# A change to a kernel

A Trainium2 kernel in raw Bass. Each change is traced through the code before it is run; then its result is given, and at the end why.

## The inputs

From the reference program:

~~~python
D_MODEL = 1024
BATCH = 1
SEQ = 512
DEPTH = 2
MIX_WIDTH = D_MODEL
ATTN_WIDTH = MIX_WIDTH // 2
POOL_WIDTH = MIX_WIDTH - ATTN_WIDTH
HEAD_DIM = 64
N_HEADS = ATTN_WIDTH // HEAD_DIM
N_KV_HEADS = 2
GROUP = N_HEADS // N_KV_HEADS
KV_WIDTH = N_KV_HEADS * HEAD_DIM
WINDOW = 128
BLOCK = 128
ROT_DIM = HEAD_DIM // 4
ROPE_THETA = 500000.0
POOL_WINDOWS = (2, 4, 8, 16)
N_POOL_GROUPS = len(POOL_WINDOWS)
POOL_GROUP_WIDTH = POOL_WIDTH // N_POOL_GROUPS
IN_WIDTH = ATTN_WIDTH + 2 * KV_WIDTH + POOL_WIDTH
D_FF = ((int(np.ceil(8 * D_MODEL / 3)) + 255) // 256) * 256
N_MOD = 6
EPS = 1e-6
NEG_INF = -1e30
DEPTH_2 = 1
HG_HEADS = 8
HG_DK = 128
HG_DV = D_MODEL // HG_HEADS
HG_DIM_K = HG_HEADS * HG_DK
HG_DIM_V = HG_HEADS * HG_DV
RET_HEADS = 4
RET_DK = 256
RET_DV = 256
RET_DIM_K = RET_HEADS * RET_DK
RET_DIM_V = RET_HEADS * RET_DV
ROPE_BASE = 10000.0
MAX_POS_OFFSET = 4096
CHUNK = 64
N_GROUPS = 4
EXPERTS_PER_GROUP = 8
N_EXPERTS = N_GROUPS * EXPERTS_PER_GROUP
def setup_inputs(seed=0):
    out = dict(first_inputs(seed))
    for name, value in second_inputs(seed + 1).items():
        if name != "x":
            out[name + "_2"] = value
    return out
def setup_inputs(seed=0):
    import zlib
    import numpy as np
    out = dict(_drawn_inputs(seed))
    spreads = {}
    factors = {'sinks': 2.987, 'b_group_2': 4.411, 'b_router_2': 2.768}
    for name, (base, spread) in spreads.items():
        noise = np.random.default_rng([zlib.crc32(name.encode()), seed]).standard_normal(out[name].shape)
        drawn = base * np.exp(spread * noise) if base else spread * noise
        out[name] = __import__('jax').numpy.asarray(drawn.astype(out[name].dtype))
    for name, factor in factors.items():
        out[name] = (out[name] * factor).astype(out[name].dtype)
    return out
~~~

## The kernel

This version passes the check below. Parts that the changes do not touch are left out, as marked.

~~~python
from contextlib import ExitStack
import concourse.bass as bass
import concourse.mybir as mybir
import numpy as np
from concourse.alu_op_type import AluOpType as ALU
F32 = mybir.dt.float32
I32 = mybir.dt.int32
F32R = mybir.dt.float32r
ACT = mybir.ActivationFunctionType
AXX = mybir.AxisListType.X
P = 128
D = 1024
KD = D // P
S = 512
T = S // P
LAYERS = 2
HEADS, HD, KVH, GROUP = 8, 64, 2, 4
QKV = HEADS * HD + 2 * KVH * HD
POOL_G = 4
# ... lines 20 to 26 left out
RING = 4
SLOT = 4096
IN_WIDTHS = (428, 428, 424)
IN_UNITS = len(IN_WIDTHS)
IN_AT = [sum(IN_WIDTHS[:c]) for c in range(IN_UNITS)]
OUT_UNITS = 2
# ... lines 33 to 36 left out
MOD_PARTS = 4
MOD_W = 2048
PRE_MIX, PRE_FFN, GATES = 0, 1, 2
MOD_GROUPS = [(PRE_MIX, 0)]
for _l in range(LAYERS):
    MOD_GROUPS += [(GATES, _l), (PRE_FFN, _l)] + ([(PRE_MIX, _l + 1)] if _l + 1 < LAYERS else [])
def layer_units():
    units = [("mod", 0, j) for j in range(MOD_PARTS)]
    for l in range(LAYERS):
        units += [("in", l, j) for j in range(IN_UNITS)]
# ... lines 47 to 53 stand in the diff
UNITS = layer_units()
UNIT_AT = {u: n for n, u in enumerate(UNITS)}
HG = 8
RH, RDK = 4, 256
# ... lines 58 to 83 left out
def unit_freed(n):
    kind, l, j = UNITS[n]
    if kind == "mod":
# ... lines 87 to 93 stand in the diff
    k0, nk = DOWN_UNITS[j]
    return "mlp_lo", MLP_PIECES * l + GU_PIECES + k0 + nk
# ... lines 96 to 101 stand in the diff
class Chain:
    def __init__(self, eng, sem):
        self.eng, self.sem, self.n = eng, sem, 0
# ... lines 105 to 157 left out
def build(nc, A, K, out, stop=None):
    with ExitStack() as ctx:
        sems = {}
        def sem(name):
            if name not in sems:
                sems[name] = ctx.enter_context(nc.semaphore(name))
            return sems[name]
        arena_size = 53200
        arena_at = (nc.sbuf_base + 31) // 32 * 32
        arena = ctx.enter_context(nc.sbuf_tensor("arena", [P, arena_size], F32))
        top = [0]
        def view(memory, at, shape):
            names = "abcd"[:len(shape)]
            return memory[:, at:at + int(np.prod(shape))].rearrange(
                f"p ({' '.join(names)}) -> p {' '.join(names)}", **dict(zip(names[1:], shape[1:])))
        split_parts = {}
        def view_r(at, shape):
            n = int(np.prod(shape))
            if (at, n) not in split_parts:
                split_parts[at, n] = nc.alloc_sbuf_tensor_at(f"split_{at}_{n}", [P, n], F32R, offset=arena_at + 4 * at)
            return view(split_parts[at, n], 0, shape)
        def take(*shape):
            at = top[0]
# ... lines 181 to 186 left out
        def take_split(*shape):
            at = align()
            take(2, *shape)
            return view_r(at, (2, *shape))
        psum = ctx.enter_context(nc.psum_tensor("psum", [P, 8, 512], F32))
        def bank(b):
            return psum[:, b, :]
# ... lines 194 to 198 left out
        mixT = hT
        ident = take(P)
# ... lines 201 to 217 left out
        sink, pscale = take(LAYERS, HEADS), take(LAYERS, POOL_G)
        ccol, csil = take(KD), take(KD)
# ... lines 220 to 228 left out
        region = top[0]
# ... lines 230 to 241 left out
        mixer_top = top[0]
# ... lines 243 to 251 left out
        take(2 * max(IN_WIDTHS))
        def in_piece(l, c, q):
            w, n = IN_WIDTHS[c], UNIT_AT["in", l, c] % RING
            at = n * SLOT + 2 * w * q
            return view(arena, at, (2, w)), view_r(IN_HI_AT[q], (2, w)), view_r(at, (2, w))
# ... lines 257 to 260 left out
        hT_hi = [view_r(hT_at + h * 4 * S, (4, S)) for h in range(2)]
        act_pieces = [view_r(hT_at + 2 * S * b, (2, S)) for b in range(4)]
        def mlp_at(p):
# ... lines 264 to 269 stand in the diff
        o_hg_at = top[0]
        o_hgT = take(HG, S)
# ... lines 272 to 326 left out
        before = take(P)
# ... lines 328 to 380 left out
        def ret_piece(u):
            hi = view_r(x_at + u % 2 * 2 * PIECE, (KD, RDK))
# ... lines 383 to 395 left out
        def w13_half(pair, k, half):
            a1, a3 = W13_AT[pair]
            w = w13[pair][0][:, k, half * HALF:(half + 1) * HALF]
            return bass.AP(w.tensor, w.offset, [[arena_size, P], [a3 - a1, 2], [1, HALF]])
        xrow = view(arena, gsig_at, (2, 512))
        ysb = view(arena, ln1_at, (2, 512))
        xsT = view(arena, ln1_at + 2 * 512, (2, KD // 2, 2 * CAP))
        gated, mg = view(arena, masks_at, (2, HALF)), view(arena, masks_at + 2 * HALF, (2, HALF))
        mgT = view(arena, rope2_at, (2, 2, P))
# ... lines 405 to 408 left out
        ang2, sin_arg, cos_arg, ang2_tmp, pos2_f, pos2_i = (o_hgT[:, a] for a in range(6))
        ready = [sem(f"slot{i}_loaded") for i in range(RING)]
# ... lines 411 to 417 stand in the diff
        def rows_of(j):
            if j >= STATIC:
                return j
            q, b = BLOCKS[j]
            return ORDER[q] + min(max(ORDER[q] - FIXED, 0), WIDE) + b
# ... lines 423 to 432 stand in the diff
                slot, done = ring[n % RING], ready[n % RING]
                if kind == "mod":
                    what, at = MOD_GROUPS[l]
                    w = A["ada_w"][at].rearrange("(p k) n -> p k n", p=P)[:, 2 * j:2 * j + 2]
                    dst = slot.rearrange("p (k n) -> p k n", k=2)
                    if what == GATES:
                        for a, c in enumerate((2 * D, 5 * D)):
                            sp.dma_start(dst[:, :, a * D:(a + 1) * D], w[:, :, c:c + D]).then_inc(done, 16)
# ... lines 441 to 449 stand in the diff
                    dst = slot.rearrange("p (h k n) -> p h k n", h=2, k=KD)
                    for a, name in enumerate(("w_gate", "w_up")):
                        w = A[name][l].rearrange("(k p) n -> p k n", p=P)
                        sp.dma_start(dst[:, a], w[:, :, 256 * j:256 * j + 256]).then_inc(done, 16)
                else:
                    k0, nk = DOWN_UNITS[j]
                    w = A["w_down"][l].rearrange("(k p) n -> p k n", p=P)
                    sp.dma_start(slot[:, 0:nk * D].rearrange("p (k n) -> p k n", k=nk), w[:, k0:k0 + nk, :]).then_inc(done, 16)
            load(0)
            for i in range(T):
                sp.dma_start(x[:, i], A["x"].rearrange("b (t p) d -> p (b t) d", p=P)[:, i]).then_inc(sem(f"x{i}_in"), 16)
# ... lines 461 to 463 left out
            def pieces(n, width, srcs, wait):
                sp.wait_ge(*wait)
                dst = ring[n % RING][:, 0:KD * width * len(srcs)].rearrange("p (s k n) -> p s k n", k=KD, n=width)
                for a, src in enumerate(srcs):
                    sp.dma_start(dst[:, a], src).then_inc(ready[n % RING], 16)
# ... lines 469 to 473 left out
            def layer_end(s):
                name, count = unit_freed(len(UNITS) - RING + s)
                return sem(name), count
            hg_units(0, 0, (layer_end(0), layer_end(1)))
            hg_units(1, 1, (layer_end(2), layer_end(3)))
            for i in range(T):
                sp.wait_ge(sem("x_ready"), x_done(LAYERS - 1, 1, i))
                sp.dma_start(x_saved[i * P:(i + 1) * P, :], x[:, i]).then_inc(sem("x_kept"), 16)
# ... lines 482 to 506 left out
            for n in range(2):
                sp.wait_ge(sem("merge_mm"), 20 + 4 * n)
                sp.dma_start(ring[n].rearrange("p (k n) -> p k n", k=4), wo[:, 4 * n:4 * n + 4, :]).then_inc(ready[n], 16)
            sp.wait_ge(sem("merge_mm"), 32)
            for i in range(T):
                sp.dma_start(x[:, i], x_saved[i * P:(i + 1) * P, :]).then_inc(sem("x_kept"), 16)
            def expert_up(e, pair, waits):
                for a, name in enumerate(("w1_2", "w3_2")):
                    sp.wait_ge(*waits[a])
# ... lines 516 to 518 left out
            def expert_down(e, slot, wait):
                sp.wait_ge(*wait)
                sp.dma_start(w2s[slot], A["w2_2"][0, e].rearrange("(k p) n -> p k n", p=P)
                             ).then_inc(sem(f"down{slot}_loaded"), 16)
# ... lines 523 to 531 left out
            sp.wait_ge(sem("routing_dve"), TABLE)
# ... lines 533 to 537 left out
            with sp.Fori(0, turns) as i:
                e = sp.value_load(table_i[0:1, bass.ds(TAB_LOOP + i, 1)].bitcast(I32), min_val=0, max_val=EXPERTS - 1)
                sp.wait_ge(sem("up_free"), i + 1)
# ... lines 541 to 545 left out
                sp.wait_ge(sem("down_free"), i + 1)
# ... lines 547 to 550 left out
            sp.wait_ge(sem(f"y{1 - LOOP_PAR}_stored"), 16 * ((STATIC + 1) // 2))
            sp.wait_ge(sem(f"y{LOOP_PAR}_stored"), turns * 16 + 16 * LOOP_USES)
            y_tokens = y_rows.rearrange("(t h) n -> t (h n)", h=2)
            for i in range(T):
                for k in range(2):
                    sp.dma_start(yg[k][i], y_tokens[k * S + i * P:k * S + (i + 1) * P, :]).then_inc(sem(f"rows{i}_in"), 16)
            for i in range(T):
                sp.wait_ge(sem("x2_pool" if i < 2 else "x2_dve"), i % 2 + 1)
                sp.dma_start(out[0, i * P:(i + 1) * P, :], x[:, i]).then_inc(sem("out_done"), 16)
            sp.wait_ge(sem("out_done"), 16 * T)
# ... lines 561 to 568 left out
        def _(pool):
# ... lines 570 to 586 left out
            def root(src, dst, i, done, taken):
# ... lines 588 to 590 left out
                g.tensor_tensor(dst[:, i:i + 1], var[:, i:i + 1], half, ALU.pow).then_inc(done, 1)
# ... lines 592 to 631 left out
            for r in range(RH):
                if r >= 2:
                    pool.wait_ge(sem("rsc_ready"), 4 * (r - 1))
                pool.dma_start(strip[:, r % 2], K["decay"][r]).then_inc(sem(f"strip{r % 2}_in"), 16)
            pool.wait_ge(sem("merge_mm"), 32)
            for dst, name in ((ln_g[:, 0], "ln1_g_2"), (ln_b[:, 0], "ln1_b_2")):
                pool.dma_start(dst, A[name][0].partition_broadcast(P)).then_inc(sem("ln0_in"), 16)
# ... lines 639 to 645 left out
            for dst, name in ((ln_g[:, 1], "ln2_g_2"), (ln_b[:, 1], "ln2_b_2")):
                pool.dma_start(dst, A[name][0].partition_broadcast(P)).then_inc(sem("ln1_in"), 16)
            def ln_root(i, count):
                pool.wait_ge(sem("ln_stats"), count)
# ... lines 650 to 687 left out
            def at(entries, j):
# ... lines 689 to 734 left out
        def _(pe):
            def need(kind, l, j):
                n = UNIT_AT[kind, l, j]
                pe.wait_ge(ready[n % RING], loaded_at[n])
                return ring[n % RING]
            def product(out, stationary, moving, start, stop):
                for n, (a, b) in enumerate(((0, 0), (0, 1), (1, 0))):
                    m = nc.tensor.matmul(out, stationary(a), moving(b), start=start and n == 0, stop=stop and n == 2)
                    yield m
# ... lines 744 to 759 left out
            def to_features(n, i, b):
                pe.wait_ge(sem("h_row"), T * n + i + 1)
                for k in range(KD):
                    m = nc.tensor.transpose(psum[:, b + k // 4, (k % 4) * P:(k % 4 + 1) * P],
                                            xr[:, i % 2, k * P:(k + 1) * P], ident)
                m.then_inc(sem("tr_mm"), 1)
            def features_ready(n, i):
                pe.wait_ge(sem("hT_act"), 2 * (T * n + i + 1))
                pe.wait_ge(sem("hT_dve"), T * n + i + 1)
            def x_to_features(i):
                pe.wait_ge(sem("x_ready"), x_done(LAYERS - 1, 1, i))
                for k in range(KD):
                    m = nc.tensor.transpose(psum[:, 2 * i + k // 4, (k % 4) * P:(k % 4 + 1) * P],
                                            x[:, i, k * P:(k + 1) * P], ident)
# ... lines 774 to 780 stand in the diff
                modulation(0, j)
            mod_columns(0, 6)
            pe.wait_ge(sem("col_ready"), 1)
            for l in range(LAYERS):
                def project(c, i):
# ... lines 786 to 792 stand in the diff
                            pass
                        if i == T - 1 and k in (1, 3, 5):
                            m.then_inc(sem("in_taken"), 1)
                    m.then_inc(sem("proj_mm"), 1)
                for i in range(T):
                    if l and i + 1 < T:
                        pe.wait_ge(sem("x_ready"), x_done(l - 1, 1, i + 1))
                        to_features(2 * l, i + 1, 2 * i + 2)
                    elif l == 0 and i == T - 1:
                        to_features(2 * l, i, 2 * i)
                    features_ready(2 * l, i)
# ... lines 804 to 817 left out
                            m = nc.tensor.matmul(o, u_i[1], poolm[:, g, 1], start=False, stop=True)
                    m.then_inc(sem("pool_mm"), 1)
# ... lines 820 to 826 stand in the diff
                pool_window(1)
                for g in range(POOL_G):
                    pool_weights(g)
                    if g + 2 < POOL_G:
                        pool_window(g + 2)
                pe.wait_ge(sem("rope_done"), l + 1)
                for c in range(6):
                    if c >= 4:
                        pe.wait_ge(sem("qkT_ready"), 6 * l + (c - 3))
                    for i in range(T):
                        src = proj[:, i, c * P:(c + 1) * P] if c < 4 else \
                            kdup[:, i, c - 4].rearrange("p a d -> p (a d)")
# ... lines 839 to 845 stand in the diff
                        if n:
                            pe.wait_ge(sem("score_free"), 16 * l + (4 * (n - 1) + 2 * jj + 2))
                        for j in (2 * jj, 2 * jj + 1):
                            for a in range(2):
                                half = slice(64 * a, 64 * a + 64)
# ... lines 851 to 855 left out
                def attend(n):
                    nk = 2 if n else 1
                    pe.wait_ge(sem("probs_ready"), 4 * l + (n + 1))
                    for g in range(4):
                        if 4 * n + g >= 2:
                            pe.wait_ge(sem("probsT_ready"), 16 * l + (4 * n + g - 1))
                        for a in range(2):
                            for b in range(nk):
                                m = nc.tensor.transpose(psum[:, 2 + g % 2, (a * nk + b) * P:(a * nk + b + 1) * P],
                                                        probs[:, n % 2, 2 * g + a, b * P:(b + 1) * P], ident)
# ... lines 866 to 872 stand in the diff
                        for b in range(nk):
                            m = nc.tensor.matmul(o, proj[:, n - nk + 1 + b, v0:v0 + HD], probsT[:, h, b],
                                                 start=b == 0, stop=b == nk - 1)
                    m.then_inc(sem("attn_mm"), 1)
                groups = [g for g, (_, at) in enumerate(MOD_GROUPS) if g and (g >= 4) == (l > 0)]
# ... lines 878 to 887 left out
                    mod_columns(g, 2 + b)
                pe.wait_ge(sem("gate_row"), l + 1)
# ... lines 890 to 912 stand in the diff
                features_ready(2 * l + 1, T - 1)
                for u in range(GU_UNITS):
# ... lines 915 to 961 left out
            def features_times(b, piece, cols):
                _, hi, lo = piece
# ... lines 964 to 967 left out
            def hg_chunk(h, b, what):
                pe.wait_ge(sem("piece_lo"), 5 * h + what + 1)
                features_times(what, hg_piece(b, what), slice(0, P)).then_inc(sem("hgp_mm"), 1)
# ... lines 971 to 992 left out
            def ret_qk(r, what):
# ... lines 994 to 998 left out
                features_times(what, ret_piece(4 * r + what // 2), slice(what % 2, RDK, 2)).then_inc(sem("retp_mm"), 1)
# ... lines 1000 to 1057 left out
            def ret_gate(r):
# ... lines 1059 to 1063 left out
                for a in range(2):
                    if r == 0 and a:
                        pe.wait_ge(sem("hg_out"), HG + 1)
                    features_times(6 + a, ret_piece(4 * r + 2), slice(a * P, (a + 1) * P)).then_inc(sem("retp_mm"), 1)
            def ret_v(r):
# ... lines 1069 to 1071 left out
                for a in range(2):
                    features_times(4 + a, ret_piece(4 * r + 3), slice(a * P, (a + 1) * P)).then_inc(sem("retp_mm"), 1)
# ... lines 1074 to 1117 left out
            for p in range(32):
# ... lines 1119 to 1132 left out
                else:
                    pe.wait_ge(sem("operand_lo"), 2 * (n // 2) + 2)
                    _, hi, lo = merge_piece(p)
# ... lines 1136 to 1154 left out
            for i in range(T):
# ... lines 1156 to 1159 left out
                for k in range(KD):
# ... lines 1161 to 1163 left out
                    _, hi, lo = out_piece(k)
# ... lines 1165 to 1222 left out
            def block_down(j, par, slot, loaded, lag, second=None):
                pe.wait_ge(sem(f"down{slot}_loaded"), loaded)
# ... lines 1225 to 1253 left out
                block_down(j, LOOP_PAR, LOOP_SLOT, i * 16 + 16 * loads, 1, second=i * 16 + 16)
                pe.wait_ge(sem("y_mm"), i + (STATIC + 1))
                pe.sem_inc(sem("down_free"), 1)
# ... lines 1257 to 1263 stand in the diff
                for done, count in squares.items():
                    if count:
                        act.wait_ge(sem(done), count)
# ... lines 1267 to 1276 left out
            def to_hT(n, i):
                l, which = n // 2, n % 2
                b = 4 + 2 * (i % 2) if which else 2 * i
                cols = slice(i * P, (i + 1) * P)
# ... lines 1281 to 1292 left out
                for h in range(2):
                    if h:
                        act.wait_ge(sem("t_half"), T * n + i + 1)
                    nc.scalar.activation(hT_hi[h][:, :, cols], full_row[:, 4 * h:4 * h + 4], ACT.Copy).then_inc(sem("hT_act"), 1)
            def in_hi(l, c, q):
                raw, hi, _ = in_piece(l, c, q)
                n = UNIT_AT["in", l, c]
                act.wait_ge(ready[n % RING], loaded_at[n])
                if c and q < 3:
                    act.wait_ge(sem("in_taken"), 3 * IN_UNITS * l + 3 * (c - 1) + q + 1)
                elif c:
                    act.wait_ge(sem("proj_mm"), IN_TILES * l + T * c)
                elif l and q == 0:
# ... lines 1306 to 1312 stand in the diff
                                     ).then_inc(sem("mod_taken"), 1)
            def mlp_hi(l, p):
                n, raw = mlp_raw(l, p)
                act.wait_ge(ready[n % RING], loaded_at[n])
# ... lines 1317 to 1320 left out
                elif 2 <= p < MLP_PIECES - 4:
                    act.wait_ge(sem("mlp_started"), MLP_PIECES * l + p)
                nc.scalar.activation(mlp_pieces[mlp_at(p)][:, 0], raw, ACT.Copy).then_inc(sem("mlp_hi"), 1)
# ... lines 1324 to 1326 left out
            for i in range(T):
                to_hT(0, i)
                if i == 0:
                    for q in range(4):
                        in_hi(0, 0, q)
# ... lines 1332 to 1334 left out
            for l in range(LAYERS):
                for c in range(1, IN_UNITS):
                    for q in range(4):
                        in_hi(l, c, q)
# ... lines 1339 to 1345 stand in the diff
                    nc.scalar.activation(qkT[:, c], bank(2 + c % 4), ACT.Copy).then_inc(sem("qkT_ready"), 1)
                def soft(n):
# ... lines 1348 to 1354 left out
                def take_probsT(n):
                    nk = 2 if n else 1
                    for g in range(4):
                        act.wait_ge(sem("probsT_mm"), 16 * l + (4 * n + g + 1))
                        nc.scalar.activation(probsT[:, 2 * g:2 * g + 2, 0:nk],
# ... lines 1360 to 1368 stand in the diff
                for n in range(T):
                    if n in last_in:
                        take_modulation(last_in[n])
# ... lines 1372 to 1377 stand in the diff
                    m.then_inc(sem("gate_taken"), 1) if j == 3 else C.link(m)
                for i in range(T):
# ... lines 1380 to 1392 left out
                for k in range(KF):
# ... lines 1394 to 1396 left out
                    nc.scalar.activation(act_pieces[mlp_at(GU_PIECES + k) % 4][:, 0], actT[:, k], ACT.Copy).then_inc(sem("acts_hi"), 1)
# ... lines 1398 to 1426 left out
            def hg_split(h, c):
                raw, hi, _ = hg_piece(h % 2, c)
                slot = 2 * (h % 2) + c // 3
                act.wait_ge(ready[slot], arrivals[slot] + hg_loads[c] * (h // 2 + 1))
# ... lines 1431 to 1437 left out
                nc.scalar.activation(hi, raw, ACT.Copy).then_inc(sem("piece_hi"), 1)
            def ret_split(u):
                raw, hi, _ = ret_piece(u)
                slot = 2 * (u // 4 % 2) + u % 4 // 2
                act.wait_ge(ready[slot], arrivals[slot] + (48, 32)[slot % 2] * (HG // 2) + 32 * (u // 8 + 1))
# ... lines 1443 to 1446 left out
                nc.scalar.activation(hi, raw, ACT.Copy).then_inc(sem("piece_hi"), 1)
            merge_base = [arrivals[n] + (48, 32)[n % 2] * (HG // 2) + 32 * (RH // 2) for n in range(RING)]
            def merge_split(p):
                raw, hi, _ = merge_piece(p)
                slot = 2 * (p // 8 % 2) + p % 8 // 4
                act.wait_ge(ready[slot], merge_base[slot] + 64 * (p // 16 + 1))
# ... lines 1453 to 1456 left out
                nc.scalar.activation(hi, raw, ACT.Copy).then_inc(sem("piece_hi"), 1)
            def out_split(k):
                raw, hi, _ = out_piece(k)
                act.wait_ge(ready[k // 4], merge_base[k // 4] + 64 * 2 + 16)
                act.wait_ge(sem("merge_mm"), 24 + k + 1)
                nc.scalar.activation(hi, raw, ACT.Copy).then_inc(sem("piece_hi"), 1)
# ... lines 1463 to 1470 left out
            def merged_split(k):
                act.wait_ge(sem("merge_taken"), 8 + k + 1)
                act.wait_ge(sem("merge_mm"), 28)
                nc.scalar.activation(hT_hi[k // 4][:, k % 4], mergedT[:, k], ACT.Copy).then_inc(sem("operand_hi"), 1)
# ... lines 1475 to 1495 left out
            def hg_vT(h):
                act.wait_ge(sem("hgp_mm"), 5 * h + 5)
                nc.scalar.activation(vT, bank(4), ACT.Copy).then_inc(sem("vT_ready"), 1)
# ... lines 1499 to 1514 left out
            def hg_norm(h):
# ... lines 1516 to 1518 left out
                nc.scalar.activation(rs_h, rs_h, ACT.Exp, scale=-0.5).then_inc(sem("sum_taken"), 1)
            def hg_head(h):
# ... lines 1521 to 1528 left out
                for s in range(T):
                    act.wait_ge(sem("hgs_mm"), 12 * h + (s + 1))
                    nc.scalar.activation(scoresT[:, s], bank(5 + s % 2), ACT.Copy).then_inc(sem("row_ready"), 1)
# ... lines 1532 to 1585 left out
            def ret_o(r):
                for a in range(2):
                    act.wait_ge(sem("ro_mm"), 2 * r + a + 1)
                    nc.scalar.activation(o_c[:, a], bank(4 + a), ACT.Copy).then_inc(sem("o_copied"), 1)
                act.wait_ge(sem("o_copied"), 2 * r + 2)
                nc.scalar.activation(o_sq, o_c, ACT.Square).then_inc(sem("rosq_ready"), 1)
            def ret_norm(r):
# ... lines 1593 to 1595 left out
                nc.scalar.activation(rrs, rrs, ACT.Exp, scale=-0.5).then_inc(sem("rsum_taken"), 1)
# ... lines 1597 to 1663 left out
            def block_y(j, par, stored):
# ... lines 1665 to 1667 left out
                nc.scalar.activation(ysb[:, par], bank(6 + par), ACT.Copy).then_inc(sem("y_taken"), 1)
# ... lines 1669 to 1681 left out
            def weigh(i):
                act.wait_ge(sem(f"rows{i}_in"), 32)
                nc.scalar.activation(yg[0][i], yg[0][i], ACT.Copy, scale=wts[:, 0, i:i + 1]).then_inc(sem("tail_act"), 1)
# ... lines 1685 to 1705 left out
        def _(dve):
# ... lines 1707 to 1730 left out
            def columns(g, b, at):
                what, l = MOD_GROUPS[g]
                dve.wait_ge(sem("modT_mm"), at)
                got = bank(b).rearrange("p (r j c) -> p j r c", r=4, j=4)[:, :, :, 0]
                b_shift, b_scale, gain = (mod_vec[:, l, what, a].rearrange("p (j r) -> p j r", j=2) for a in range(3))
                shift, scale = (mod_col[:, l, what, a].rearrange("p (j r) -> p j r", j=2) for a in range(2))
# ... lines 1737 to 1739 left out
                v.tensor_tensor(scale, scale, gain, ALU.mult).then_inc(sem("col_ready"), 1)
# ... lines 1741 to 1745 left out
            def to_hT(n, i):
                l, which = n // 2, n % 2
                b = 4 + 2 * (i % 2) if which else 2 * i
                cols = slice(i * P, (i + 1) * P)
# ... lines 1750 to 1761 left out
                for h in range(2):
                    dve.wait_ge(sem("hT_act"), 2 * (T * n + i) + h + 1)
                    m = v.tensor_tensor((hT_lo if which else mix_lo)[h][:, :, cols], full_row[:, 4 * h:4 * h + 4],
                                        hT_hi[h][:, :, cols].bitcast(F32), ALU.subtract)
# ... lines 1766 to 1773 stand in the diff
                                ALU.subtract).then_inc(sem("mlp_lo"), 1)
            def post_norm(n, i):
# ... lines 1776 to 1778 left out
                dve.wait_ge(sem("gate_taken"), l + 1)
                dve.wait_ge(sem("post_rstd"), T * n + i + 1)
                if i:
# ... lines 1782 to 1784 left out
                    elif i >= 2 and l + 1 < LAYERS:
# ... lines 1786 to 1809 left out
            for l in range(LAYERS):
# ... lines 1811 to 1833 left out
                for i in range(T):
# ... lines 1835 to 1837 left out
                    C.link(v.tensor_tensor(t1, r[0], r[1], ALU.subtract))
                    C.link(v.tensor_tensor(t2, r[2], r[3], ALU.add))
                C.settle()
                for i in range(T):
                    for b in range(2):
# ... lines 1843 to 1851 stand in the diff
                    win = window[:, 0:2 * P] if n else window[:, P:2 * P]
                    for j in range(4):
# ... lines 1854 to 1866 left out
                def normalise(n):
                    nk = 2 * P if n else P
                    b = n % 2
                    dve.wait_ge(sem("exp_done"), 4 * l + (n + 1))
                    C.link(v.tensor_tensor(den[:, b], rsum[:, b], esink[:, b], ALU.add))
                    C.settle()
                    C.link(v.reciprocal(den[:, b], den[:, b]))
                    C.settle()
                    d3 = den[:, b].rearrange("p (h a) -> p h a", a=1).to_broadcast([P, HEADS, nk])
                    v.tensor_tensor(probs[:, b, :, 0:nk], probs[:, b, :, 0:nk], d3, ALU.mult
                                    ).then_inc(sem("probs_ready"), 1)
                mask(0)
# ... lines 1879 to 1885 stand in the diff
                    post_norm(2 * l, i)
                    scaled_row(2 * l + 1, i)
# ... lines 1888 to 1898 left out
                for k in range(KF):
# ... lines 1900 to 1902 left out
                    v.tensor_tensor(act_pieces[mlp_at(GU_PIECES + k) % 4][:, 1], actT[:, k], act_pieces[mlp_at(GU_PIECES + k) % 4][:, 0].bitcast(F32),
                                    ALU.subtract).then_inc(sem("acts_lo"), 1)
# ... lines 1905 to 1925 left out
            for i in range(T):
                dve.wait_ge(sem("xT_ready"), i + 1)
                for q in range(2):
                    cols = slice(i * P, (i + 1) * P)
# ... lines 1930 to 1932 left out
            def hg_lo(h, c):
                raw, hi, lo = hg_piece(h % 2, c)
                dve.wait_ge(sem("piece_hi"), 5 * h + c + 1)
                v.tensor_tensor(lo, raw, hi.bitcast(F32), ALU.subtract).then_inc(sem("piece_lo"), 1)
            def ret_lo(u):
                raw, hi, lo = ret_piece(u)
                dve.wait_ge(sem("piece_hi"), RET_PIECES + u + 1)
                v.tensor_tensor(lo, raw, hi.bitcast(F32), ALU.subtract).then_inc(sem("piece_lo"), 1)
            def merge_lo(p):
                raw, hi, lo = merge_piece(p)
                dve.wait_ge(sem("piece_hi"), MERGE_PIECES + p + 1)
                v.tensor_tensor(lo, raw, hi.bitcast(F32), ALU.subtract).then_inc(sem("piece_lo"), 1)
            def out_lo(k):
                raw, hi, lo = out_piece(k)
                dve.wait_ge(sem("piece_hi"), OUT_PIECES + k + 1)
                v.tensor_tensor(lo, raw, hi.bitcast(F32), ALU.subtract).then_inc(sem("piece_lo"), 1)
            def branch_split_lo(which):
                for h in range(2):
                    dve.wait_ge(sem("operand_hi"), 2 * which + h + 1)
                    v.tensor_tensor(branch_lo[which][h], branch_raw[which][:, 4 * h:4 * h + 4], branch_hi[h].bitcast(F32),
                                    ALU.subtract).then_inc(sem("operand_lo"), 1)
            def merged_split_lo(k):
                dve.wait_ge(sem("operand_hi"), 4 + k + 1)
                v.tensor_tensor(merged_lo[k // 4][:, k % 4], mergedT[:, k], hT_hi[k // 4][:, k % 4].bitcast(F32),
                                ALU.subtract).then_inc(sem("operand_lo"), 1)
# ... lines 1958 to 1965 left out
            v.tensor_tensor(one_lb, one_lb, mx[:, 0], ALU.subtract).then_inc(sem("dve_consts"), 1)
# ... lines 1967 to 2009 left out
            def level_sub(h, l):
# ... lines 2011 to 2020 left out
                v.tensor_tensor(ek[:, :, 1], cx[:, :, 1], ref_b, ALU.subtract).then_inc(sem("sub_ready"), 1)
# ... lines 2022 to 2429 left out
def kernel(**inputs):
# ... lines 2431 to 2433 left out
    arrays, A, K = {}, {}, {}
    for name, a in inputs.items():
        a = np.ascontiguousarray(a)
        arrays["in_" + name] = a
        A[name] = nc.dram_tensor("in_" + name, a.shape, mybir.dt.from_np(a.dtype), kind="ExternalInput").ap()
    for name, a in {**shape_constants(), **laid_out(inputs)}.items():
        arrays["const_" + name] = a
        K[name] = nc.dram_tensor("const_" + name, a.shape, F32, kind="ExternalInput").ap()
# ... lines 2442 to 2445 left out
~~~

## The check

Each version is built for the chip and then run in the instruction-level simulator with its race detector on. The run must end, and the outputs must be finite and agree with the reference within bounds. A version can fail by a data race, a semaphore race, a deadlock, NaN or inf, wrong values, a read of memory that it has not written, or a refusal by the build. The simulator fills memory that was never written with NaN and refuses most reads of bytes that still belong to an earlier tile.

## Change 1, to the kernel above

~~~diff
--- before.py
+++ after.py
@@ -47,7 +47,7 @@
         for g, (_, at) in enumerate(MOD_GROUPS):
             if l == LAYERS - 1 and at == l and g >= 4 or l == 0 and 1 <= g < 4:
                 units += [("mod", g, j) for j in range(MOD_PARTS)]
-        units += [("out", l, j) for j in range(OUT_UNITS)]
+        units += [("out", l, j) for j in range(OUT_UNITS)] + [("high", l, j) for j in range(OUT_UNITS)]
         units += [("gu", l, j) for j in range(GU_UNITS)]
         units += [("down", l, j) for j in range(len(DOWN_UNITS))]
     return units
@@ -87,7 +87,7 @@
         return "mod_mm", MOD_PARTS * l + j + 1
     if kind == "in":
         return "proj_mm", IN_TILES * l + T * (j + 1)
-    if kind == "out":
+    if kind in ("out", "high"):
         return "out_mm", T * (l + 1)
     if kind == "gu":
         return "mlp_lo", MLP_PIECES * l + 4 * (j + 1)
@@ -96,6 +96,7 @@
 PIECE = 1024
 IN_TILES = T * IN_UNITS
 IN_PIECES = 4 * IN_UNITS
+LAYER_PIECES = IN_PIECES + KD
 WEIGHED, SQUARED, NORMED = (1, 2, 4, 7), (3, 6, 9, 11), (5, 8, 10, 12)
 ONEHOTS, RANKS, AT, ENTRIES, X_LIST, Y_LIST, TABLE = 1, 2, 3, 4, 6, 7, 8
 MEAN, SCALED = (1, 2, 3, 5), (4, 6, 7, 8)
@@ -264,6 +265,13 @@
             return p % 2 if p < MLP_PIECES - 4 else (2, 3, 4, 1)[p - MLP_PIECES + 4]
         def hT_part(a, k):
             return (hT_hi, hT_lo)[a][k // 4][:, k % 4]
+        mixed_lo = [view_r(at, (4, S)) for at in (region + S, mixer_top)]
+        assert mixer_top + 4 * S <= arena_size
+        def mixed_part(a, k):
+            return (hT_hi, mixed_lo)[a][k // 4][:, k % 4]
+        def mixed_w(l, k):
+            at, high = (UNIT_AT[kind, l, k // 4] % RING * SLOT + k % 4 * PIECE for kind in ("out", "high"))
+            return view(arena, at, (PIECE,)), view_r(high, (PIECE,)), view_r(at, (PIECE,))
         def mix_part(a, k):
             return (hT_hi, mix_lo)[a][k // 4][:, k % 4]
         top[0] = small_top
@@ -411,7 +419,7 @@
         arrivals, loaded_at = [0] * RING, []
         for n, (kind, l, j) in enumerate(UNITS):
             twice = kind == "gu" or kind == "mod" and MOD_GROUPS[l][0] == GATES
-            arrivals[n % RING] += 32 if twice else 16
+            arrivals[n % RING] += 0 if kind == "high" else 32 if twice else 16
             loaded_at.append(arrivals[n % RING])
         def x_done(l, which, i):
             return T * (2 * l + which) + i + 1
@@ -423,10 +431,12 @@
         block = ctx.enter_context(nc.Block())
         @block.sync
         def _(sp):
-            sp.dma_start(ccol, A["c"].rearrange("b (p k) -> p (b k)", p=P)).then_inc(sem("c_in"), 16)
-            sp.dma_start(ident, K["ident"]).then_inc(sem("ident_in"), 16)
+            sp.dma_start(ccol, A["c"].rearrange("b (p k) -> p (b k)", p=P)).then_inc(sem("first_in"), 16)
+            sp.dma_start(ident, K["ident"]).then_inc(sem("first_in"), 16)
             def load(n):
                 kind, l, j = UNITS[n]
+                if kind == "high":
+                    return
                 if n >= RING:
                     name, count = unit_freed(n - RING)
                     sp.wait_ge(sem(name), count)
@@ -441,9 +451,12 @@
                     else:
                         c = 3 * D * (what == PRE_FFN)
                         sp.dma_start(dst, w[:, :, c:c + MOD_W]).then_inc(done, 16)
-                elif kind in ("in", "out"):
-                    name, at, width = ("w_in", IN_AT[j], IN_WIDTHS[j]) if kind == "in" else ("w_out", 512 * j, 512)
-                    w = A[name][l].rearrange("(k p) n -> p k n", p=P)
+                elif kind == "out":
+                    w = A["w_out"][l].rearrange("(k p) n -> p k n", p=P)
+                    sp.dma_start(slot.rearrange("p (k n) -> p k n", k=4), w[:, 4 * j:4 * j + 4, :]).then_inc(done, 16)
+                elif kind == "in":
+                    at, width = IN_AT[j], IN_WIDTHS[j]
+                    w = A["w_in"][l].rearrange("(k p) n -> p k n", p=P)
                     sp.dma_start(slot[:, 0:KD * width].rearrange("p (k n) -> p k n", k=KD),
                                  w[:, :, at:at + width]).then_inc(done, 16)
                 elif kind == "gu":
@@ -774,7 +787,7 @@
                 m.then_inc(sem("xT_mm"), 1)
             pe.wait_ge(sem("dve_consts"), 1)
             modulation(0, 0)
-            pe.wait_ge(sem("ident_in"), 16)
+            pe.wait_ge(sem("first_in"), 32)
             for i in range(T - 1):
                 to_features(0, i, 2 * i)
             for j in range(1, MOD_PARTS):
@@ -786,7 +799,7 @@
                     w = IN_WIDTHS[c]
                     for k in range(KD):
                         if i == 0 and k % 2 == 0:
-                            pe.wait_ge(sem("in_lo"), IN_PIECES * l + 4 * c + k // 2 + 1)
+                            pe.wait_ge(sem("layer_lo"), LAYER_PIECES * l + 4 * c + k // 2 + 1)
                         _, hi, lo = in_piece(l, c, k // 2)
                         for m in product(psum[:, 2 * i + c % 2, 0:w], lambda h: mix_part(h, k)[:, i * P:(i + 1) * P],
                                          lambda h: (hi, lo)[h][:, k % 2], k == 0, k == KD - 1):
@@ -820,7 +833,7 @@
                 def pool_weights(g):
                     pe.wait_ge(sem("pooled_ready"), 4 * l + (g + 1))
                     if g >= 2:
-                        pe.wait_ge(sem("poolT_ready"), 4 * l + (g - 1))
+                        pe.wait_ge(sem("mixed_lo"), 2 * T * l + (g - 1))
                     nc.tensor.matmul(bank(6 + g % 2), poolw[:, g], pooled[:, g % 2], start=True, stop=True
                                      ).then_inc(sem("poolw_mm"), 1)
                 pool_window(0)
@@ -839,7 +852,7 @@
                         m = nc.tensor.transpose(psum[:, 2 + c % 4, i * P:(i + 1) * P], src, ident)
                     m.then_inc(sem("qkT_mm"), 1)
                 pe.wait_ge(sem("qkT_ready"), 6 * l + 6)
-                pe.wait_ge(sem("poolT_ready"), 4 * l + 4)
+                pe.wait_ge(sem("mixed_lo"), 2 * T * l + T)
                 def scores(n):
                     k0, nk = (n - 1, 2 * P) if n else (0, P)
                     for jj in range(KVH):
@@ -866,7 +879,7 @@
                         m.then_inc(sem("probsT_mm"), 1)
                     pe.wait_ge(sem("probsT_ready"), 16 * l + (4 * n + 4))
                     if n:
-                        pe.wait_ge(sem("attnT_ready"), 4 * l + n)
+                        pe.wait_ge(sem("mixed_lo"), 2 * T * l + T + n)
                     for h in range(HEADS):
                         v0 = HEADS * HD + KVH * HD + (h // GROUP) * HD
                         o = psum[64 * (h % 2):64 * (h % 2) + 64, 0, (h // 2) * P:(h // 2 + 1) * P]
@@ -890,23 +903,29 @@
                 for j in range(4):
                     nc.tensor.matmul(bank(4 + j), one_row[:, j], gate_row, start=True, stop=True
                                      ).then_inc(sem("gate_mm"), 1)
-                pe.wait_ge(sem("attnT_ready"), 4 * l + 4)
-                w_halves = [need("out", l, c).rearrange("p (k n) -> p k n", k=KD) for c in range(OUT_UNITS)]
                 for i in range(T):
+                    if i == 0:
+                        pe.wait_ge(sem("poolT_ready"), 4 * l + 4)
+                        pe.wait_ge(sem("attnT_ready"), 4 * l + 4)
+                        pe.wait_ge(sem("mixed_lo"), 2 * T * (l + 1))
                     if i == 1:
                         pe.wait_ge(sem("col_ready"), 3 + l)
                     if i >= 2:
                         pe.wait_ge(sem("x_ready"), x_done(l, 0, i - 2))
-                    for c in range(OUT_UNITS):
-                        for k in range(KD):
-                            m = nc.tensor.matmul(bank(2 * (i % 2) + c), mixT[:, k, i * P:(i + 1) * P], w_halves[c][:, k],
-                                                 start=k == 0, stop=k == KD - 1)
-                            if c == 1 and k == KD // 2 - 1 and i:
-                                if i >= 3:
-                                    features_ready(2 * l + 1, i - 3)
-                                elif i == 1:
-                                    pe.wait_ge(sem("gate_taken"), l + 1)
-                                to_features(2 * l + 1, i - 1, 4 + 2 * ((i - 1) % 2))
+                    for k in range(KD):
+                        if i == 0:
+                            pe.wait_ge(sem("layer_lo"), LAYER_PIECES * l + IN_PIECES + k + 1)
+                        _, high, low = mixed_w(l, k)
+                        for c in range(2):
+                            for m in product(bank(2 * (i % 2) + c), lambda h: mixed_part(h, k)[:, i * P:(i + 1) * P],
+                                             lambda h: (high, low)[h][:, 512 * c:512 * c + 512], k == 0, k == KD - 1):
+                                pass
+                        if k == KD // 2 - 1 and i:
+                            if i >= 3:
+                                features_ready(2 * l + 1, i - 3)
+                            elif i == 1:
+                                pe.wait_ge(sem("gate_taken"), l + 1)
+                            to_features(2 * l + 1, i - 1, 4 + 2 * ((i - 1) % 2))
                     m.then_inc(sem("out_mm"), 1)
                 features_ready(2 * l + 1, T - 3)
                 to_features(2 * l + 1, T - 1, 6)
@@ -1257,7 +1276,7 @@
         @block.scalar
         def _(act):
             C = Chain(act, sem("act_order"))
-            act.wait_ge(sem("c_in"), 16)
+            act.wait_ge(sem("first_in"), 32)
             nc.scalar.activation(csil, ccol, ACT.Silu).then_inc(sem("act_consts"), 1)
             squares = {"pre_sq": 0, "post_sq": 0}
             def square(name, src, dst):
@@ -1306,7 +1325,7 @@
                     act.wait_ge(sem("acts_lo"), KF * l)
                 elif l and q >= 2:
                     act.wait_ge(sem("down_mm"), T * l)
-                nc.scalar.activation(hi, raw, ACT.Copy).then_inc(sem("in_hi"), 1)
+                nc.scalar.activation(hi, raw, ACT.Copy).then_inc(sem("layer_hi"), 1)
             def take_modulation(g):
                 act.wait_ge(sem("mod_mm"), MOD_PARTS * (g + 1))
                 nc.scalar.activation(mod_row[:, MOD_GROUPS[g][0]], bank(7 if g == 0 else 1), ACT.Copy
@@ -1339,7 +1358,7 @@
                 act.wait_ge(sem("layer_in"), 64 * l + 64)
                 for g in range(POOL_G):
                     act.wait_ge(sem("poolw_mm"), 4 * l + (g + 1))
-                    nc.scalar.activation(mixT[:, 4 + g], bank(6 + g % 2), ACT.Copy, scale=pscale[:, l, g:g + 1]
+                    nc.scalar.activation(mixed_part(0, 4 + g), bank(6 + g % 2), ACT.Copy, scale=pscale[:, l, g:g + 1]
                                          ).then_inc(sem("poolT_ready"), 1)
                 for c in range(6):
                     act.wait_ge(sem("qkT_mm"), 6 * l + (c + 1))
@@ -1360,9 +1379,16 @@
                                              bank(2 + g % 2)[:, 0:2 * nk * P].rearrange("p (h b t) -> p h b t", h=2, b=nk),
                                              ACT.Copy).then_inc(sem("probsT_ready"), 1)
                     act.wait_ge(sem("attn_mm"), 4 * l + (n + 1))
-                    nc.scalar.activation(mixT[:, 0:4, n * P:(n + 1) * P],
+                    nc.scalar.activation(hT_hi[0][:, :, n * P:(n + 1) * P],
                                          bank(0).rearrange("p (k t) -> p k t", k=4), ACT.Copy
                                          ).then_inc(sem("attnT_ready"), 1)
+                def out_hi(k):
+                    raw, high, _ = mixed_w(l, k)
+                    n, h = UNIT_AT["out", l, k // 4], UNIT_AT["high", l, k // 4]
+                    act.wait_ge(ready[n % RING], loaded_at[n])
+                    name, count = unit_freed(h - RING)
+                    act.wait_ge(sem(name), count)
+                    nc.scalar.activation(high, raw, ACT.Copy).then_inc(sem("layer_hi"), 1)
                 groups = [g for g, (_, at) in enumerate(MOD_GROUPS) if g and (g >= 4) == (l > 0)]
                 last_in = {(MOD_PARTS * (a + 1) - 1) // len(groups): g for a, g in enumerate(groups)}
                 soft(0)
@@ -1372,6 +1398,9 @@
                     if n + 1 < T:
                         soft(n + 1)
                     take_probsT(n)
+                    if n >= 2:
+                        for k in range(4 * (n - 2), 4 * (n - 2) + 4):
+                            out_hi(k)
                 for j in range(4):
                     act.wait_ge(sem("gate_mm"), 4 * l + j + 1)
                     m = nc.scalar.activation((gate_m, gate_f)[j // 2][:, 512 * (j % 2):512 * (j % 2) + 512], bank(4 + j), ACT.Copy)
@@ -1766,8 +1795,8 @@
                     m.then_inc(sem("hT_dve"), 1) if h else C.link(m)
             def in_lo(l, c, q):
                 raw, hi, lo = in_piece(l, c, q)
-                dve.wait_ge(sem("in_hi"), IN_PIECES * l + 4 * c + q + 1)
-                v.tensor_tensor(lo, raw, hi.bitcast(F32), ALU.subtract).then_inc(sem("in_lo"), 1)
+                dve.wait_ge(sem("layer_hi"), LAYER_PIECES * l + 4 * c + q + 1)
+                v.tensor_tensor(lo, raw, hi.bitcast(F32), ALU.subtract).then_inc(sem("layer_lo"), 1)
             def mlp_lo(l, p):
                 dve.wait_ge(sem("mlp_hi"), MLP_PIECES * l + (p + 1))
                 v.tensor_tensor(mlp_pieces[mlp_at(p)][:, 1], mlp_raw(l, p)[1], mlp_pieces[mlp_at(p)][:, 0].bitcast(F32),
@@ -1843,9 +1872,26 @@
                         k = proj[:, i, 512:640].rearrange("p (g d) -> p g d", g=KVH)
                         m = v.tensor_copy(kdup[:, i, :, b], k)
                         m.then_inc(sem("rope_done"), 1) if i == T - 1 and b else C.link(m)
+                def pooled_lo(g):
+                    dve.wait_ge(sem("poolT_ready"), 4 * l + g + 1)
+                    v.scalar_tensor_tensor(out=mixed_part(1, 4 + g), in0=bank(6 + g % 2), scalar=pscale[:, l, g:g + 1],
+                                           in1=mixed_part(0, 4 + g).bitcast(F32), op0=ALU.mult, op1=ALU.subtract
+                                           ).then_inc(sem("mixed_lo"), 1)
+                def attn_lo(n):
+                    cols = slice(n * P, (n + 1) * P)
+                    dve.wait_ge(sem("attnT_ready"), 4 * l + n + 1)
+                    v.tensor_tensor(mixed_lo[0][:, :, cols], bank(0).rearrange("p (k t) -> p k t", k=4),
+                                    hT_hi[0][:, :, cols].bitcast(F32), ALU.subtract).then_inc(sem("mixed_lo"), 1)
+                def out_lo(k):
+                    raw, high, low = mixed_w(l, k)
+                    dve.wait_ge(sem("layer_hi"), LAYER_PIECES * l + IN_PIECES + k + 1)
+                    v.tensor_tensor(low, raw, high.bitcast(F32), ALU.subtract).then_inc(sem("layer_lo"), 1)
                 for g in range(POOL_G):
                     dve.wait_ge(sem("pool_mm"), 4 * l + (g + 1))
                     v.tensor_copy(pooled[:, g % 2], bank(2 + g % 2)).then_inc(sem("pooled_ready"), 1)
+                    if g:
+                        pooled_lo(g - 1)
+                pooled_lo(POOL_G - 1)
                 def mask(n):
                     nk = 2 * P if n else P
                     b = n % 2
@@ -1879,7 +1925,14 @@
                 for n in range(T):
                     if n + 1 < T:
                         mask(n + 1)
-                    normalise(n)
+                    if n < T - 1:
+                        normalise(n)
+                    if n == T - 2:
+                        normalise(n + 1)
+                    attn_lo(n)
+                    if n >= 2:
+                        for k in range(4 * (n - 2), 4 * (n - 2) + 4):
+                            out_lo(k)
                 for b, g in enumerate(groups[1:]):
                     columns(g, 2 + b, g if l == 0 else g - 1)
                 for i in range(T):
~~~

### Trace

1. Hunks in order.
- `UNITS` gains two "high" units after "out"; `unit_freed` treats them as `out_mm`; `LAYER_PIECES` = 12 + 8 = 20.
- New views: `mixed_lo` at `region + S` and `mixer_top`, and `mixed_w` in ring slots.
- `arrivals` adds 0 for "high". `c_in` and `ident_in` become `first_in`. `load` skips "high" and loads `w_out` by rows k.
- PE: `layer_lo` and `mixed_lo` waits; the output projection becomes three products per k and c.
- ACT: `layer_hi`, writes to `hT_hi`, and `out_hi`.
- DVE: `pooled_lo`, `attn_lo`, `out_lo`, with `normalise(3)` moved forward.

2. `first_in`: two DMAs add 16 each, and both waits ask for the full 32, so a partial completion of either cannot pass. This merge is sound. Hidden uses of the old names cannot be seen.

3. Ring positions. In layer 0, mod is 0-3, in 4-6, mods of groups 1-3 are 7-18, out 19 and 20 (slots 3, 0), high 21 and 22 (slots 1, 2), and gu starts at 23. D_FF is 2816, so there are 11 gu units; eight down units of at most three k tiles end at 41. In layer 1, in is 42-44, mod 45-52, out 53 and 54 (slots 1, 2), high 55 and 56 (slots 3, 0), and the total is 76. `layer_end(s)` uses `len(UNITS) - RING + s`, which needs a multiple of 4; 76 is one. Later counts use `arrivals`, computed from the same table.

4. Can `out_hi` overwrite live modulation weights? For k=0, h=21 and `unit_freed(17)` is ("mod",3,2), `mod_mm` 15. For k=4, h=22 gives unit 18, `mod_mm` 16. In layer 1 units 51 and 52 give 23 and 24. Each is the last PE read of that slot. A matmul's increment fires on completion and matmuls complete in order, so the overwrite is ordered. The next tenants 25 and 26 wait `out_mm` 4. Units 23 and 24 do too.

5. Does that wait deadlock? `last_in` for l=0 is {1:1, 2:2, 3:3}, which fits three parts per n. Part (3,2) is index 10, so PE issues it at n=3, while ACT asks for it at n=2. By then ACT has done `soft(3)` and `take_probsT(2)`. PE can finish `attend(2)`: its `mixed_lo` wait is T+2, met by `attn_lo(1)`. The passing ACT order already put `take_modulation(3)` before `take_probsT(3)`, and `attend(3)` at g=2 needs `probsT_ready` 13, so PE must issue those modulation parts earlier. Their row bank was freed by `take_modulation(2)`, before `out_hi(0)`. In layer 1, {1:4, 3:5} gives index 6 at n=3, the same case.

6. DVE against that. At n=0 the order is `mask(1)`, `normalise(0)`, `attn_lo(0)`. PE's scores(1) needs frees from `mask(0)`, so `attend(0)` proceeds. At n=2 it is `mask(3)`, `normalise(2)`, `normalise(3)`, `attn_lo(2)`, `out_lo(0..3)`. `exp_done` 4 comes from `soft(3)`, before ACT's `take_probsT(2)`. `attend(3)` waits `mixed_lo` T+3, given by `attn_lo(2)` ahead of `out_lo`. At n=3, `attn_lo(3)` precedes `out_lo(4..7)`. No cycle appears. `normalise(3)` uses half 1 of `probs`, while `attend(2)` reads half 0.

7. Pool part. `pool_weights(2)` waits `mixed_lo` 1, which is `pooled_lo(0)`, issued at DVE g=1 and fed by `poolw_mm` 1. `pool_weights(3)` waits 2, given at g=2. Copy g=3 waits `pool_mm` 4 from `pool_window(3)`, issued after `pool_weights(1)`. Banks 6 and 7 are read by ACT, then by DVE after `poolT_ready`, then rewritten after `mixed_lo`. Before scores PE waits 2T·l+4. The order holds.

8. Attention output bank 0: ACT reads, DVE reads after `attnT_ready`, and PE rewrites after `mixed_lo` 2T·l+T+n. At the output stage PE waits 2T(l+1) before bank 0. Bank 1 was drained by modulation; banks 2 and 3 keep the `col_ready` 3+l wait (3, then 4). So no new bank collision is found.

9. Operands. `scalar_tensor_tensor` has one PSUM tensor, one SBUF tensor and a [P,1] scalar; the PSUM page forbids two PSUM tensor inputs to VectorE, and this has one. It forms `bank * pscale - high`, the residual of what ACT wrote. The weight low part overwrites raw element for element, with equal address and shape. `hT_hi[1][:, g]` covers the bytes of `mixT[:, 4 + g]`.

10. Counts and layout. Per layer ACT issues 12 `in_hi` then 8 `out_hi`, and DVE mirrors this, so the offset is 20·l+12+k+1. The DMA writes [k, n] with 4 × 1024 words; `mixed_w` takes `k % 4 * PIECE`, and c picks 512 columns. Each c has its own bank; start is only k=0's first product and stop is k=7's last. The transposes at k=3 go to banks 4-7 and leave both open groups alone. The last matmul, k=7 and c=1, carries `out_mm`.

11. Is `mixed_lo` overwritten while read? Four rows of 512 at each address are 2048 words, and the assert bounds the second. PE reads tile i's columns up to `out_mm`. MLP pieces cannot intrude: `mlp_hi` waits for a gu load, and the first, unit 23, waits `out_mm` 4. `hT_hi` columns of tile i-1 are rewritten only after product i-1, because its transpose follows. Whether `hT_lo`, `proj` or the norm scratch overlap `region + S` rests on lines left out.

12. The gu load now comes late. If ACT called `mlp_hi` before serving tile 2, PE could not reach `out_mm` 4. Those ACT lines are left out, so no fault can be asserted.

13. Weighing: slots, counts, banks and cross-engine order agree on the printed lines. The riskiest new access is `out_hi` writing a modulation slot; `act.wait_ge(sem(name), count)` with `unit_freed(h - RING)` closes it. The remaining doubt is the hidden placement of `mixed_lo` neighbours and of early `mlp_hi` calls. The forecast is a pass.

Verdict before the run: it passes the check (chance of passing: 69 in 100).

### Result

The version passed the check. It also gave the right result on a Trainium2 chip.

## Why change 1 passed

A near version failed with a data race:

~~~text
PsumBankConflict: PSUM bank conflict (core 0): PE WRITE(psum) and the earlier DVE READ(psum) both use PSUM bank 0, partitions 0-31, and nothing orders them: the earlier instruction is DVE instruction #170 and engine PE is only synchronized with DVE instructions through #166.
Prior Instruction I-15089 : DVE TensorTensor wait:S[attnT_ready]>=4 out=[dt.float32r@split_35216_2048_64_set+384:[[2048, 128], [512, 4], [1, 128]]] in=[dt.float32@psum_set:[[4096, 128], [1, 512]], dt.float32@split_20480_2048_58_set+384:[[2048, 128], [512, 4], [1, 128]]] op=AluOpType.subtract  update:S[mixed_lo]++1
[cut]
~~~

From that version to this one:

~~~diff
--- before.py
+++ after.py
@@ -908,9 +908,9 @@
                         pe.wait_ge(sem("poolT_ready"), 4 * l + 4)
                         pe.wait_ge(sem("attnT_ready"), 4 * l + 4)
+                        pe.wait_ge(sem("mixed_lo"), 2 * T * (l + 1))
                     if i == 1:
                         pe.wait_ge(sem("col_ready"), 3 + l)
                     if i >= 2:
                         pe.wait_ge(sem("x_ready"), x_done(l, 0, i - 2))
-                    pe.wait_ge(sem("mixed_lo"), 2 * T * l + T + i + 1)
                     for k in range(KD):
                         if i == 0:
~~~

The easiest place to break is the first output tile. Its k=0, c=0 products write `bank(0)`, which still holds the last attention block until both ACT and DVE have read it. `attnT_ready` covers only the ACT copy. The DVE read in `attn_lo(3)` is covered by `pe.wait_ge(sem("mixed_lo"), 2 * T * (l + 1))`: four `pooled_lo` and four `attn_lo` increments per layer make 8 in layer 0.

The near version waited `2 * T * l + T + i + 1`, which is 5 at i=0. `attend(3)` had already required 7, so that wait ordered nothing new. The message names the leftover pair: a PE write and DVE #170, a subtract at column offset 384 that waits `attnT_ready` >= 4, on bank 0. PE was ordered only through #166. That is likely `out_lo(0)`, reached by the `layer_lo` wait of k=0, with `out_lo(1)` to `out_lo(3)` before #170.

The message supplies the checker's rule. The PSUM page gives the chip's: two engines in one bank and quadrant at once raise `PSUM_COLLISION`. The later tiles' columns are safe too, since the total covers all four `attn_lo` calls.

The trace in hindsight. The forecast was right. Step 8 decided it: PE waits for 2T(l+1) `mixed_lo` increments before it writes bank 0. The recount agrees: 8 per layer, the last from `attn_lo(3)`. The pass settles, in the simulator, two doubts that rested on left-out lines: the neighbours of `region + S` in step 11 and early `mlp_hi` calls in step 12. Step 5 inferred the order of the modulation parts from ACT's order, because the PE lines are left out; the run ended without deadlock. Step 6 took the frees for `scores(1)` from left-out `mask` lines. The chip run gave the right result.

To carry over. When a second engine starts reading a PSUM bank that TensorE reuses, check that the wait before the first reuse counts that engine's last read, and not a per-tile count which an earlier wait already exceeds.
